# A change to a kernel

A Trainium2 kernel in raw Bass. Each change is traced through the code before it is run; then its result is given, and at the end why.

## The inputs

From the reference program:

~~~python
D_MODEL = 1024
BATCH = 1
SEQ = 512
DEPTH = 2
DEC_BATCH = 1
DEC_SEQ = 512
PAST_LEN = 128
GRID_W = 64
EPS = 1e-6
MLA_HEADS = 8
QK_NOPE = 64
QK_ROPE = 32
V_DIM = 64
Q_LORA = 256
KV_LORA = 256
ROPE_THETA = 10000.0
ATTN_BLOCK = 128
MLA_WIDTH = MLA_HEADS * V_DIM
NA_HEADS = 8
NA_DIM = 64
NA_WIN_H = 8
NA_WIN_W = 16
NA_WIDTH = NA_HEADS * NA_DIM
MIX0_WIDTH = MLA_WIDTH + NA_WIDTH
IN0_SIZES = (Q_LORA, KV_LORA, QK_ROPE, NA_WIDTH, NA_WIDTH, NA_WIDTH, MIX0_WIDTH)
IN0_WIDTH = sum(IN0_SIZES)
ML_HEADS = 4
ML_INNER = 2 * D_MODEL
ML_DIM = ML_INNER // ML_HEADS
ML_CONV = 5
QKV_BLOCK = 4
QKV_NB = ML_INNER // QKV_BLOCK
ML_CHUNK = 128
N_EVEN = (DEPTH + 1) // 2
N_ODD = DEPTH // 2
kernel_name = 'hybrid_mla_natten_mlstm_encoder'
~~~

The reference program's inputs, by name, type and shape:

~~~text
x_prompt: float32 [1, 512, 1024]
x_sample: float32 [1, 512, 1024]
c_prompt: float32 [1, 1024]
c_sample: float32 [1, 1024]
g_norm: float32 [2, 1024]
w_ada: float32 [2, 1024, 3072]
b_ada: float32 [2, 3072]
g_final: float32 [1024]
w_in0: float32 [1, 1024, 3104]
g_qlat: float32 [1, 256]
g_kvlat: float32 [1, 256]
w_uq: float32 [1, 256, 768]
w_ukv: float32 [1, 256, 1024]
na_rpb: float32 [1, 8, 15, 31]
w_out0: float32 [1, 1024, 1024]
w_in1: float32 [1, 1024, 4096]
conv_w: float32 [1, 5, 2048]
conv_b: float32 [1, 2048]
w_q: float32 [1, 512, 4, 4]
w_k: float32 [1, 512, 4, 4]
w_v: float32 [1, 512, 4, 4]
w_gate: float32 [1, 6144, 16]
b_gate: float32 [1, 16]
g_mh: float32 [1, 2048]
skip: float32 [1, 2048]
w_out1: float32 [1, 2048, 1024]
~~~

## The kernel

This version passes the check below. Parts that the changes do not touch are left out, as marked.

~~~python
from collections import namedtuple
import concourse.bass as bass
from concourse import mybir
F32 = mybir.dt.float32
F32R = mybir.dt.float32r
ALU = mybir.AluOpType
ACT = mybir.ActivationFunctionType
AX = mybir.AxisListType
P = 128
D = 1024
T = 512
G = 2
DC = D // P
TM = T // P
EPS = 1e-6
LAT = 256
HEADS = 8
NOPE, ROPE, VD = 64, 32, 64
QK = NOPE + ROPE
NA_D = 64
GRID_W = 64
ROWS = T // GRID_W
WIN_W = 16
# ... lines 24 to 33 left out
VA = dict(c=(0, 16), gn=(16, 32), bada=(32, 80), gfin=(80, 88), gq=(88, 90), gkv=(90, 92), convb=(92, 108))
# ... lines 35 to 42 left out
CONST_EARLY = CONST["perm"][0]
FOLD_QKV, FOLD_GATE, FOLD_BIF, FOLD_W = 0, 3 * 64, 3 * 64 + 3 * 16 * 16, 3 * 64 + 3 * 16 * 16 + 2
B_LAT, B_NAQK, B_NAV, B_KR = 0, 4, 12, 16
B_GATE, B_OUT0 = 17, 25
B_ZEARLY, B_XM, B_Z, B_OUT1 = 33, 35, 49, 65
B_END = 81
# ... lines 49 to 60 stand in the diff
    z_out0=128, z_out1=128, z_sg=16)
Group = namedtuple("Group", "a_sync a_gpsimd a_tensor a_scalar a_vector e_sync e_gpsimd e_tensor e_scalar e_vector act_split dve_split stream_weights"
                           " dve_h act_h n_square n_gpsimd n_tensor n_rstd fin_tensor fin_rstd fin_scale fin_out")
def out1_block(b):
    quad, n = divmod(b - B_OUT1, 8)
    return 4 * quad + n % 4, n // 4
def trunk(nc, xs, rows_in, fold_in, w_ada, blocks_in, up_q, up_kv, rpb_pad, const_in, out):
# ... lines 68 to 71 left out
    t2_masked = nc.dram_tensor("t2_masked", (HEADS, P, BANDS * GRID_W), F32, kind="Internal").ap()
    sems = {}
    def sem(name):
        if name not in sems:
            sems[name] = nc.alloc_semaphore(name)
        return sems[name]
# ... lines 78 to 80 left out
    def take(n, at=None):
        lo = free[0] if at is None else at
        if at is None:
            free[0] += (n + 7) // 8 * 8
        assert lo + n <= 53200, (lo, n)
        return nc.alloc_sbuf_tensor_at(f"at_{lo}_{n}", [P, n], F32, offset=arena_at + 4 * lo)[:, :]
    def chunks(ap, w):
        return ap.rearrange("p (c w) -> p c w", w=w)
    def take_r(name, n, at=None):
        lo = free[0] if at is None else at
        if at is None:
            free[0] += n
        assert lo + n <= 53200, (name, lo, n)
        return nc.alloc_sbuf_tensor_at(name, [P, n], F32R, offset=arena_at + 4 * lo)[:, :]
# ... lines 95 to 109 left out
    xT_lo = free[0]
    xT = chunks(take(DC * T), T)
# ... lines 112 to 119 left out
    acc_lo = free[0]
# ... lines 121 to 128 left out
    rows = chunks(take(2 * P), P)
    fold_src = take(FOLD_W)
    Araw = fold_src[:, FOLD_QKV:FOLD_GATE].rearrange("p (w c i) -> p w c i", w=3, i=4)
    wg = chunks(fold_src[:, FOLD_GATE:FOLD_BIF], 16)
    assert free[0] <= LAYER + 32 * T
    def pair(name, hi_at, lo_at, n=DC):
        return (chunks(take_r(name + "_hi", n * T, at=hi_at), T), chunks(take_r(name + "_lo", n * T, at=lo_at), T))
    W0 = LAYER
    N0 = W0 + 12 * T
    Q0 = N0 + 24 * T
    K0, V0 = Q0 + 8 * T, Q0 + 16 * T
    at_layer()
    uq = chunks(take(2 * 768), 768)
    kr = take(T)
    lat = chunks(take(4 * T), T)
    ukv = chunks(take(2 * 1024), 1024)
    assert free[0] <= N0
    Pt = take(8 * T, at=W0).rearrange("p (s u t) -> p s u t", s=4, t=T)
    T2 = chunks(take(2 * 896, at=W0 + 8 * T), 896)
    PT = [take(2 * T, at=at) for at in (V0 + 4 * T, V0 + 6 * T, N0 + 16 * T, N0 + 18 * T)]
    assert W0 + 8 * T + 2 * 896 <= N0
    sg_new = chunks(take(2 * T, at=V0), T)
    sg0 = chunks(take(2 * T, at=htmp_lo), T)
    otmp = [take(T, at=rstd_lo), take(T, at=acc_lo)]
    sq = chunks(take(2 * T, at=W0 + 4 * T), T)
    naq = pair("naq", N0, N0 + 4 * T, n=4)
    nak = pair("nak", N0 + 8 * T, N0 + 12 * T, n=4)
    def by_token(at):
        return take(4 * T, at=at).rearrange("p (m h d) -> p m h d", m=TM, h=HEADS)
# ... lines 158 to 165 stand in the diff
    navT = chunks(take(2 * T, at=htmp_lo), T)
    lsq = chunks(take(4 * T, at=N0 + 20 * T), T)
    ada_q = [take(2 * T, at=V0 + n * T) for n in (2, 9)]
    ada_rows = take(T, at=acc_lo)
    nsq = chunks(take(2 * T, at=N0 + 22 * T), T)
    nacc = take(T, at=V0)
    x_next = chunks(take(DC * T, at=V0 + T), T)
    y_rstd = take(T, at=V0)
    lnl = chunks(take(2 * T, at=V0 + 4 * T), T)
    lrs = chunks(take(2 * T, at=V0 + 6 * T), T)
    free[0] = V0 + 8 * T
# ... lines 177 to 179 left out
    h_A = pair("h_a", Q0, K0)
    o_hl = take_r("o_d", 2 * DC * T, at=Q0).rearrange("p (c s t) -> p s c t", s=2, t=T)
    o_D = (o_hl[:, 0], o_hl[:, 1])
    y_E = pair("y_e", N0, N0 + DC * T)
    at_layer()
    xm = chunks(take(IC * T), T)
    xc = chunks(take(IC * T), T)
    L1 = free[0]
    h_E = pair("h_e", L1, L1 + DC * T)
    free[0] = L1 + 2 * DC * T
    yconv = chunks(take(2 * T, at=free[0]), T)
    sq1 = chunks(take(2 * T, at=L1), T)
    u_H = pair("u_h", LAYER, LAYER + IC * T, n=IC)
    Vs = pair("v_g", L1, L1 + 4 * T, n=4)
    pts = pair("pt_g", L1 + 8 * T, L1 + 12 * T, n=4)
    kks = pair("kk_g", xT_lo, xT_lo + 4 * T, n=4)
    Dm = chunks(take(4 * T, at=L1 + 16 * T), T)
    gA = take(T, at=L1 + 20 * T)[0:8, :]
    xcs = pair("xc_g", L1 + 21 * T, L1 + 25 * T, n=4)
    sz = chunks(take(2 * T, at=L1 + 29 * T), T)
    assert L1 + 31 * T <= 53200
    Pn = chunks(take(4 * T, at=ring_lo + 2 * T), T)
# ... lines 202 to 213 left out
    def ps(n):
        return PS[n // 2][:, n % 2 * T:n % 2 * T + T]
# ... lines 216 to 229 left out
    def ada_part(p, k, q, n):
        col = 2 * DC * p + 4 * q
# ... lines 232 to 255 left out
    def ada_add(dve, p):
        dve.wait_ge(sem("ada_T"), p + 1)
        lo = VA["bada"][0] + 2 * DC * p
# ... lines 259 to 277 left out
                sp.dma_start(xT, xs[0]).then_inc(sem("xT_in"), 16)
# ... lines 279 to 325 left out
        act.wait_ge(sem("xT_in"), 16)
# ... lines 327 to 367 left out
    def group(g):
        def at(name, n):
            return PER_GROUP[name] * g + n
# ... lines 371 to 378 left out
                act.wait_ge(sem("blk_done"), n - PAIRS + 1)
# ... lines 380 to 427 left out
        def act_h(act, n, l, h, which=range(DC)):
# ... lines 429 to 431 left out
        def pe_project_two(pe, b, outs, src, h_use):
            steps = [(e, k) for k in range(DC - 2) for e in range(2)] + [(0, DC - 2), (0, DC - 1), (1, DC - 2), (1, DC - 1)]
            for e, k in steps:
# ... lines 435 to 440 left out
                if k == DC - 1:
                    last.then_inc(sem("blk_done"), 1)
        def pe_project(pe, b, out_ap, src):
# ... lines 444 to 447 left out
            last.then_inc(sem("blk_done"), 1)
# ... lines 449 to 452 left out
        def n_gpsimd(pool):
            for c in range(DC - 1):
# ... lines 455 to 457 left out
                else:
                    pool.wait_ge(sem("nx_add"), at("nx_add", c))
                    pool.tensor_tensor(nacc, nacc, nsq[:, c % 2], ALU.add).then_inc(sem("nx_add"), 1)
# ... lines 461 to 465 left out
        def n_rstd(act, bank):
            act.preload_act_table(ACT.Ln)
            act.wait_ge(sem("nx_ms"), at("nx_ms", 1))
            act.activation(rstd, ps(bank), ACT.Ln, bias=cst("eps"), scale=1.0 / D).then_inc(sem("nx_ln"), 1)
            act.wait_ge(sem("nx_ln"), at("nx_ln", 1))
            act.activation(rstd, rstd, ACT.Exp, scale=-0.5).then_inc(sem("rstd_done"), 1)
        def fin_tensor(pe, bank):
# ... lines 473 to 475 left out
            pe.matmul(ps(bank), cst("ones"), sq1[:, (DC - 1) % 2], start=False, stop=True).then_inc(sem("ms_full"), 1)
        def fin_rstd(act, bank):
            act.preload_act_table(ACT.Ln)
            act.wait_ge(sem("ms_full"), at("ms_full", 2))
            act.activation(y_rstd, ps(bank), ACT.Ln, bias=cst("eps"), scale=1.0 / D).then_inc(sem("fin_ms"), 1)
            act.wait_ge(sem("fin_ms"), at("fin_ms", 1))
            act.activation(y_rstd, y_rstd, ACT.Exp, scale=-0.5).then_inc(sem("fin_rs"), 1)
        def fin_scale(dve, j):
            dve.wait_ge(sem("fin_rs"), at("fin_rs", 1))
            dve.wait_ge(sem("x_gfin"), at("x_gfin", j + 1))
            dve.tensor_tensor(xT[:, j], xT[:, j], y_rstd, ALU.mult).then_inc(sem("fin_y"), 1)
        def fin_out(eng, j):
            eng.wait_ge(sem("fin_y"), at("fin_y", j + 1))
            eng.dma_start(out[g, j * P:(j + 1) * P, :], xT[:, j]).then_inc(sem("y_out"), 16)
        FIN_BANK = 6
        def a_sync(sp):
# ... lines 492 to 494 left out
            def bias_tables(h):
                if h < HEADS:
# ... lines 497 to 506 left out
            for b in range(B_OUT0):
                if b == 1:
                    if g == 0:
                        sp.wait_ge(sem("p_fold"), IC)
                    else:
                        sp.wait_ge(sem("blk_done"), B_END * g + 1)
                    latent_weights()
                if g == 0 and 5 <= b < 5 + 2 * (HEADS + 1) and b % 2:
                    bias_tables((b - 5) // 2)
                if g == 0 and b in ADA_AT and ADA_AT[b] + 1 < ADA_STEPS:
                    ada_load(sp, ADA_AT[b] + 1)
# ... lines 518 to 527 stand in the diff
                    sp.dma_start(sg_kept[c], sg_new[:, c % 2]).then_inc(sem(f"sg_out{c % 2}"), 16)
            if g == 0:
                sp.wait_ge(sem("t2_out"), at("t2_out", 16 * HEADS))
            for n in range(2):
                sp.wait_ge(sem(f"sg_out{n}"), at(f"sg_out{n}", 16 * (DC // 2)))
            stream_weights(sp, B_OUT0)
        def a_gpsimd(pool):
# ... lines 535 to 538 left out
            for h in range(HEADS):
                pool.wait_ge(sem(f"t2_raw{h % 2}"), at(f"t2_raw{h % 2}", 32 * (h // 2 + 1)))
                t = T2raw[:, h % 2].rearrange("p (e k) -> p e k", k=GRID_W)
                pool.tensor_tensor(t, t, band, ALU.add).then_inc(sem("t2_band"), 1)
        def a_tensor(pe):
            def token_major(c):
                if c == 0:
                    pe.wait_ge(sem("rstd_done"), at("rstd_done", 1))
                pe.wait_ge(sem("a_dve" if c % 2 else "a_act"), at("a_dve" if c % 2 else "a_act", 2 + c // 2 + 1))
                if c >= 2:
                    pe.wait_ge(sem("nav_out"), at("nav_out", c - 1))
                for m in range(TM):
                    last = pe.transpose(ps(7 if c % 2 else 4)[:, m * P:(m + 1) * P],
                                        navT[:, c % 2, m * P:(m + 1) * P], ident)
                last.then_inc(sem("nav_full"), 1)
            def bank_free(b):
                if b < B_NAQK:
                    pe.wait_ge(sem("a_dve" if b % 2 else "a_act"), at("a_dve" if b % 2 else "a_act", b // 2 + 1))
                elif b < B_NAV:
                    pe.wait_ge(sem("naqk_lo"), at("naqk_lo", b - B_NAQK + 1))
                elif b < B_KR:
                    pe.wait_ge(sem("a_dve" if b % 2 else "a_act"), at("a_dve" if b % 2 else "a_act", 2 + (b - B_NAV) // 2 + 1))
                elif b == B_KR:
                    pe.wait_ge(sem("kr_done"), at("kr_done", 1))
                else:
                    pe.wait_ge(sem("sg_done"), at("sg_done", b - B_GATE + 1))
            for b in range(B_OUT0):
                if b == B_NAQK + 4:
                    for n in range(2):
                        if n == 1 and g:
                            pe.wait_ge(sem("fin_ms"), g)
                        pe.wait_ge(sem("lat_sq"), at("lat_sq", 2 * (n + 1)))
                        for c in range(2):
                            last = pe.matmul(ps(5 + n), cst("ones"), lsq[:, 2 * n + c], start=(c == 0), stop=(c == 1))
                        last.then_inc(sem("lat_ms"), 1)
# ... lines 574 to 590 left out
                if g == 0:
# ... lines 592 to 594 left out
                    if b == B_NAV + 1:
                        pe.wait_ge(sem("lat_ln"), at("lat_ln", 2))
# ... lines 597 to 599 left out
        def a_vector(dve):
            for b in range(B_OUT0):
                if b < B_NAQK and b % 2:
                    dve.wait_ge(sem("blk_done"), at("blk_done", b + 1))
                    dve.tensor_copy(lat[:, b], ps(b % 4)).then_inc(sem("a_dve"), 1)
                if b == B_NAV + 3:
                    for n, rs in enumerate((lrs[:, 0], lrs[:, 1])):
                        dve.wait_ge(sem("lat_rstd"), at("lat_rstd", n + 1))
# ... lines 608 to 611 left out
                if B_NAV <= b < B_KR and b % 2:
                    dve.wait_ge(sem("blk_done"), at("blk_done", b + 1))
                    dve.tensor_copy(navT[:, (b - B_NAV) % 2], ps(b % 4)).then_inc(sem("a_dve"), 1)
                if B_NAQK <= b < B_NAV:
                    n = b - B_NAQK
                    dve.wait_ge(sem("naqk_hi"), at("naqk_hi", n + 1))
                    o = (naq if n < 4 else nak)
                    if n < 4:
                        dve.scalar_tensor_tensor(naq[1][:, n], ps(b % 4), NA_D ** -0.5, naq[0][:, n].bitcast(F32),
                                                 ALU.mult, ALU.subtract).then_inc(sem("naqk_lo"), 1)
                    else:
                        dve.tensor_tensor(nak[1][:, n - 4], ps(b % 4), nak[0][:, n - 4].bitcast(F32), ALU.subtract)\
                            .then_inc(sem("naqk_lo"), 1)
# ... lines 625 to 636 left out
        def a_scalar(act):
            def nav_evict(c):
                act.wait_ge(sem("nav_full"), at("nav_full", c + 1))
                act.activation(nav[:, :, 2 * c:2 * c + 2], ps(7 if c % 2 else 4).rearrange("p (m h d) -> p m h d", m=TM, h=2),
                               ACT.Copy).then_inc(sem("nav_out"), 1)
            for b in range(B_OUT0):
                if b == 3 and g:
                    groups[g - 1].fin_rstd(act, FIN_BANK)
                if b == B_NAQK + 2:
                    for c in range(4):
                        act.wait_ge(sem("a_dve" if c % 2 else "a_act"), at("a_dve" if c % 2 else "a_act", c // 2 + 1))
                        act.activation(lsq[:, c], lat[:, c], ACT.Square).then_inc(sem("lat_sq"), 1)
                if b == B_NAV:
                    for n in range(2):
                        act.wait_ge(sem("lat_ms"), at("lat_ms", n + 1))
                        act.activation(lnl[:, n], ps(5 + n), ACT.Ln, bias=cst("eps"), scale=1.0 / LAT)\
                            .then_inc(sem("lat_ln"), 1)
                    for n in range(2):
                        act.wait_ge(sem("lat_ln"), at("lat_ln", n + 1))
                        act.activation(lrs[:, n], lnl[:, n], ACT.Exp, scale=-0.5).then_inc(sem("lat_rstd"), 1)
                if b < B_NAQK and b % 2 == 0:
                    act.wait_ge(sem("blk_done"), at("blk_done", b + 1))
                    act.activation(lat[:, b], ps(b % 4), ACT.Copy).then_inc(sem("a_act"), 1)
                if B_NAQK <= b < B_NAV:
                    n = b - B_NAQK
                    act.wait_ge(sem("blk_done"), at("blk_done", b + 1))
                    if n < 4:
                        act.activation(naq[0][:, n], ps(b % 4), ACT.Copy, scale=NA_D ** -0.5).then_inc(sem("naqk_hi"), 1)
                    else:
                        act.activation(nak[0][:, n - 4], ps(b % 4), ACT.Copy).then_inc(sem("naqk_hi"), 1)
                if B_NAV <= b < B_KR and b % 2 == 0:
                    act.wait_ge(sem("blk_done"), at("blk_done", b + 1))
                    act.activation(navT[:, (b - B_NAV) % 2], ps(b % 4), ACT.Copy).then_inc(sem("a_act"), 1)
                if b == B_KR:
                    act.wait_ge(sem("blk_done"), at("blk_done", b + 1))
                    act.activation(kr[0:32, :], ps(b % 4)[0:32], ACT.Copy).then_inc(sem("kr_done"), 1)
                if b >= B_GATE:
                    c = b - B_GATE
                    act.wait_ge(sem("blk_done"), at("blk_done", b + 1))
# ... lines 676 to 681 left out
                if B_NAV + 2 <= b < B_NAV + 2 + TM:
                    nav_evict(b - B_NAV - 2)
        QS = QK ** -0.5
        J_KR, J_QPE, J_QN, J_QR, J_KN, J_END = 0, 1, 3, 7, 9, 13
        def b_bank(n):
            return ps((n + 4) % 8 if n < 8 else n - 8)
        def b_scalar(act):
            for n in range(2):
                act.wait_ge(sem("b_full"), at("b_full", J_QPE + n + 1))
# ... lines 691 to 702 stand in the diff
        def b_vector(dve):
            if g == 0:
                dve.wait_ge(sem("const_in"), 16)
            dve.wait_ge(sem("b_full"), at("b_full", J_KR + 1))
# ... lines 707 to 727 stand in the diff
                pool.wait_ge(sem(f"sg_out{n}"), at(f"sg_out{n}", 16 * (DC // 2)))
            pool.tensor_tensor(t0[0:32, 2], kr[0:32, :], cst("cos", 32), ALU.mult).then_inc(sem("b_t0"), 1)
            for k in range(2):
                pool.wait_ge(sem("b_act"), at("b_act", k + 1))
                pool.tensor_tensor(t0[:, k], qpe[:, k], cst("cos"), ALU.mult).then_inc(sem("b_t0"), 1)
        def b_tensor(pe):
# ... lines 734 to 736 left out
            perm0 = CONST["perm"][0]
            for n in range(J_END):
                o = b_bank(n)
                if g == 0 and n == TURN_BANK[2] - 4:
                    pe.wait_ge(sem("mod_set"), 5)
# ... lines 742 to 748 stand in the diff
                    pe.wait_ge(sem("b_t1"), at("b_t1", 1))
                if n == J_KR:
                    last = pe.matmul(o[0:32], const[0:32, perm0:perm0 + 32], kr[0:32, :], start=True, stop=True)
                elif J_QR <= n < J_KN:
                    pe.wait_ge(sem("b_act"), at("b_act", n - J_QR + 1))
                    last = pe.matmul(o, cst("perm"), qpe[:, n - J_QR], start=True, stop=True)
                else:
                    for k in range(2):
                        if n < J_QN:
                            q0 = 512 + (n - J_QPE) * P
                            l, x = uq[:, k, q0:q0 + P], lat[:, k]
                        elif n < J_QR:
                            l, x = uq[:, k, (n - J_QN) * P:(n - J_QN + 1) * P], lat[:, k]
                        else:
                            l, x = ukv[:, k, (n - J_KN) * P:(n - J_KN + 1) * P], lat[:, 2 + k]
                        last = pe.matmul(o, l, x, start=(k == 0), stop=(k == 1))
                last.then_inc(sem("b_full"), 1)
        HALVES = 2 * HEADS * 2
        def attention_pair(j):
            quad, e = divmod(j, 2)
            return 2 * (quad // 2) + e, quad % 2
        LT, LV, LO = 3, 4, 5
        MLA_END = HALVES // 2
        def s_bank(j):
            return 2 * (j % 2)
        V_BANK = (6, 7, 6, 7)
        def c_sync(sp):
            def bias(h):
                if h >= 2:
                    sp.wait_ge(sem("c_max"), at("c_max", MLA_END + 4 * ((h - 2) // 2) + 2 + h % 2 + 1))
                sp.dma_start(T2[:, h % 2], t2_masked[h]).then_inc(sem(f"t2_in{h % 2}"), 16)
            def gate(c):
# ... lines 781 to 787 stand in the diff
            sp.wait_ge(sem("b_v"), at("b_v", TM))
            for h in range(2):
# ... lines 790 to 801 stand in the diff
                    last = pe.matmul(ps(V_BANK[m]), lat[:, 2 + k, m * P:(m + 1) * P], ukv[:, k, 512:1024],
# ... lines 803 to 823 stand in the diff
                n = (u - HEADS) // 2
                if j == MLA_END:
                    pe.wait_ge(sem("c_exp"), at("c_exp", j))
                else:
                    pe.wait_ge(sem("c_max"), at("c_max", j))
                for m in range(2):
                    col = (2 * half + m) * P
                    for s, (a, b) in enumerate(((0, 0), (0, 1), (1, 0))):
                        for e in range(2):
                            r = 64 * e
                            last = pe.matmul(ps(s_bank(j + e) + m), naq[a][r:r + 64, n, col:col + P], nak[b][r:r + 64, n],
                                             start=(s == 0), stop=(s == 2))
                            if m == 1 and s == 2:
                                last.then_inc(sem("c_s"), 1)
            def turn(j):
# ... lines 839 to 845 stand in the diff
                        for e in range(2):
# ... lines 847 to 867 stand in the diff
            for i in range(HALVES + LV):
                if i < MLA_END:
                    score_pair(i)
                    if i < TM:
                        latent_values(i)
                elif i < HALVES and i % 2 == 0:
                    score_quad(i)
                if LT <= i < HALVES + LT:
                    turn(i - LT)
# ... lines 877 to 883 stand in the diff
                    out0(pe, j, k)
            for j in range(2, DC):
                for k in range(DC):
                    out0(pe, j, k)
        def c_vector(dve):
            def lo_o(c):
                dve.wait_ge(sem("d_hi"), at("d_hi", c + 1))
                dve.tensor_tensor(o_D[1][:, c], otmp[c % 2], o_D[0][:, c].bitcast(F32), ALU.subtract).then_inc(sem("d_o"), 1)
            for i in range(HALVES + 7):
                if i >= 8 and i % 4 == 0:
                    c = i // 4 - 2
                    dve.wait_ge(sem("c_pv"), at("c_pv", 4 * c + 4))
                    dve.wait_ge(sem(f"sg_in{c % 2}"), at(f"sg_in{c % 2}", 16 * (c // 2 + 1)))
                    dve.tensor_tensor(otmp[c % 2], ps(6 + c % 2), sg0[:, c % 2], ALU.mult).then_inc(sem("d_tmp"), 1)
# ... lines 898 to 903 left out
                if i < HALVES:
                    u, half = attention_pair(i)
                    dve.wait_ge(sem("c_s"), at("c_s", i + 1))
                    if u < HEADS:
                        dve.tensor_reduce(nmx[:, 2 * i:2 * i + 2], ps2(i % 2).rearrange("p (e t) -> p e t", e=2), AX.X,
                                          ALU.max, negate=True).then_inc(sem("c_max"), 1)
                    else:
                        h = u - HEADS
                        if half == 0:
                            dve.wait_ge(sem(f"t2_in{h % 2}"), at(f"t2_in{h % 2}", 16 * (h // 2 + 1)))
                        dve.wait_ge(sem("c_t"), at("c_t", 2 * (i - 3)))
                        for e in range(2):
                            col = 6 - 2 * (2 * half + e)
                            bias = T2[:, h % 2].rearrange("p (e k) -> p e k", k=GRID_W)[:, col:col + ROWS, ::-1]
                            last = dve.tensor_tensor_reduce(chunks(Pt[:, i % 4, e], GRID_W),
                                                            chunks(ps(s_bank(i) + e), GRID_W), bias, -1.0, 3.0e38,
                                                            ALU.add, ALU.min, nmx[:, 2 * i + e:2 * i + e + 1])
                        last.then_inc(sem("c_max"), 1)
                if LT <= i < HALVES + LT:
                    j = i - LT
                    dve.wait_ge(sem("c_t"), at("c_t", 2 * j + 2))
                    if j >= 4:
                        dve.wait_ge(sem("c_pv"), at("c_pv", j - 3))
                    dve.tensor_copy(PT[j % 4][:, T:2 * T], ps(5)).then_inc(sem("c_pd"), 1)
        def c_scalar(act):
            for i in range(HALVES + LO + 1):
                if i >= 9 and i % 4 == 1:
                    c = i // 4 - 2
                    act.wait_ge(sem("d_tmp"), at("d_tmp", c + 1))
                    act.activation(o_D[0][:, c], otmp[c % 2], ACT.Copy).then_inc(sem("d_hi"), 1)
                if i < TM:
                    act.wait_ge(sem("b_vf"), at("b_vf", i + 1))
                    act.activation(vmla[:, i], ps(V_BANK[i]).rearrange("p (h d) -> p h d", d=VD), ACT.Copy).then_inc(sem("b_v"), 1)
                if LT <= i < HALVES + LT:
                    j = i - LT
                    act.wait_ge(sem("c_t"), at("c_t", 2 * j + 1))
                    if j >= 4:
                        act.wait_ge(sem("c_pv"), at("c_pv", j - 3))
                    act.activation(PT[j % 4][:, 0:T], ps(4), ACT.Copy).then_inc(sem("c_pa"), 1)
                if i < HALVES:
                    u = attention_pair(i)[0]
                    act.wait_ge(sem("c_max"), at("c_max", i + 1))
                    if i == 3:
                        act.wait_ge(sem("b_vf"), at("b_vf", TM))
                    if i >= 4:
                        act.wait_ge(sem("c_t"), at("c_t", 2 * (i - 3)))
                    for e in range(2):
# ... lines 951 to 954 left out
                        else:
                            last = act.activation(Pt[:, i % 4, e], Pt[:, i % 4, e], ACT.Exp, bias=nmx[:, n:n + 1],
                                                  scale=-1.0, accum_out=rsum[:, n:n + 1])
# ... lines 958 to 966 left out
        def out0(pe, j, k):
# ... lines 968 to 978 left out
            if k == DC - 1:
                last.then_inc(sem("blk_done"), 1)
        def d_tensor(pe):
            for c in range(2):
# ... lines 983 to 996 left out
                        pe_mean_square(pe, 1, MS_BANK, sq)
                last.then_inc(sem("blk_done"), 1)
        def d_vector(dve):
            dve.wait_ge(sem("shl"), at("shl", 1))
            dve.tensor_tensor(shl[:, :, 1], mod[:, 1, 0:DC, g], shl[:, :, 0].bitcast(F32), ALU.subtract).then_inc(sem("shl"), 1)
# ... lines 1002 to 1008 stand in the diff
                    dve_split(dve, B_OUT0 + j + PAIRS)
                dve.wait_ge(sem("y_hi"), at("y_hi", j + 1))
                dve.scalar_tensor_tensor(y_E[1][:, j], xT[:, j], scl[:, 1, j, g:g + 1], y_E[0][:, j].bitcast(F32),
                                         ALU.mult, ALU.subtract).then_inc(sem("y_lo"), 1)
            dve_split(dve, B_OUT0 + DC - 1 + PAIRS)
        def d_scalar(act):
            for j in range(DC):
# ... lines 1016 to 1018 left out
                act.activation(y_E[0][:, j], xT[:, j], ACT.Copy, scale=scl[:, 1, j, g:g + 1]).then_inc(sem("y_hi"), 1)
                if j >= 2:
                    act.wait_ge(sem("sq_added"), at("sq_added", j - 1))
                act.activation(sq[:, j % 2], xT[:, j], ACT.Square).then_inc(sem("sq_done"), 1)
            act_split(act, B_OUT0 + DC - 1 + PAIRS)
        def d_sync(sp):
            stream_weights(sp, B_ZEARLY)
            sp.wait_ge(sem("x_upd"), at("x_upd", DC))
            sp.dma_start(x_kept, xT.rearrange("p c w -> p (c w)")).then_inc(sem("x_out"), 16)
# ... lines 1028 to 1042 left out
        def pe_first_two(pe):
            for e, part in ((0, range(6)), (1, range(4)), (0, (6, 7)), (1, range(4, DC))):
# ... lines 1045 to 1050 left out
                if k == DC - 1:
                    last.then_inc(sem("blk_done"), 1)
        def act_up(act):
            act.preload_act_table(ACT.Ln)
            act.wait_ge(sem("ms_full"), at("ms_full", 1))
            act.activation(rstd, ps(MS_BANK), ACT.Ln, bias=cst("eps"), scale=1.0 / D).then_inc(sem("ln_done"), 1)
            act.wait_ge(sem("ln_done"), at("ln_done", 1))
            act.activation(rstd, rstd, ACT.Exp, scale=-0.5).then_inc(sem("rstd_done"), 1)
# ... lines 1059 to 1067 left out
            for c in range(IC):
                act.wait_ge(sem("blk_done"), at("blk_done", B_XM + c + 1))
                act.activation(xm[:, c], up_bank(c), ACT.Copy).then_inc(sem("e_xm"), 1)
# ... lines 1071 to 1076 left out
        def dve_up(dve):
# ... lines 1078 to 1080 left out
            dve.wait_ge(sem("blk_done"), at("blk_done", B_ZEARLY + 2))
            dve.tensor_reduce(zb, ps(Z_BANK + 2)[:, 0:4].rearrange("p (e s) -> p e s", s=2), AX.X, ALU.add).then_inc(sem("z_bias"), 1)
            for c in range(2):
                dve.wait_ge(sem("blk_done"), at("blk_done", B_ZEARLY + c + 1))
                dve.tensor_tensor(sz[:, c], ps(Z_BANK + c), rstd, ALU.mult).then_inc(sem("z_norm"), 1)
            for c in range(IC):
# ... lines 1087 to 1092 left out
                for n, t in enumerate((0, 1, 3, 4)):
                    d = t - 2
                    lo, hi = max(0, -d), T - max(0, d)
# ... lines 1096 to 1230 left out
        def e_tensor(pe):
# ... lines 1232 to 1313 left out
            def out1(b):
                j, half = out1_block(b)
# ... lines 1316 to 1325 left out
                last.then_inc(sem("blk_done"), 1)
# ... lines 1327 to 1365 left out
        def e_scalar(act):
# ... lines 1367 to 1378 left out
            def decay(h, i):
# ... lines 1380 to 1385 left out
                for d in range(2):
# ... lines 1387 to 1390 left out
                    lo, hi = (0, i * P) if d == 0 else ((i + 1) * P, T)
                    if hi > lo:
                        act.activation(sl[:, lo:hi], Abc[:, d, lo:hi], ACT.Exp, bias=a).then_inc(sem("g_D"), 1)
            def normalise(h, m):
                act.wait_ge(sem("g_rs"), at("g_rs", 4 * h + m + 1))
                act.activation(xm[:, h * HC + m], ps(4 + m), ACT.Identity, bias=hrs[:, 4 + m:5 + m],
                               scale=hrs[:, m:m + 1]).then_inc(sem("g_hn"), 1)
# ... lines 1398 to 1413 left out
                act.wait_ge(sem("blk_done"), at("blk_done", B_Z + c + 1))
# ... lines 1415 to 1462 left out
            for b in range(B_TAIL + 1, B_END):
# ... lines 1464 to 1477 left out
                j, half = out1_block(b)
# ... lines 1479 to 1485 left out
        def e_vector(dve):
# ... lines 1487 to 1533 left out
            def weights(h, i):
# ... lines 1535 to 1538 left out
                for d in range(2):
                    lo, hi = reach(d, i)
# ... lines 1541 to 1551 left out
                lo, hi = i * P, (i + 1) * P
# ... lines 1553 to 1637 left out
            for b in range(B_TAIL + 2, B_END):
# ... lines 1639 to 1644 left out
                j, half = out1_block(b)
                if half:
                    dve.wait_ge(sem("blk_done"), at("blk_done", b + 1))
# ... lines 1648 to 1662 left out
            sp.wait_ge(sem("y_out"), 16 * DC * G)
# ... lines 1664 to 1690 left out
def constants():
# ... lines 1692 to 1711 left out
    col, key = np.arange(P)[:, None] % GRID_W, np.arange(GRID_W)[None, ::-1]
    lo = np.clip(col - WIN_W // 2, 0, GRID_W - WIN_W)
# ... lines 1714 to 1741 left out
def blocks(w_in0, w_out0, w_in1, w_out1):
# ... lines 1743 to 1746 left out
    for b in range(B_END):
# ... lines 1748 to 1763 left out
        else:
            j, half = out1_block(b)
# ... lines 1766 to 1780 left out
def padded(rpb):
    import numpy as np
    c = np.zeros((HEADS * RPB_R, PADW), np.float32)
    lo = GRID_W - WIN_W
# ... lines 1785 to 1806 left out
~~~

## The check

Each version is built for the chip and then run in the instruction-level simulator with its race detector on. The run must end, and the outputs must be finite and agree with the reference within bounds. A version can fail by a data race, a semaphore race, a deadlock, NaN or inf, wrong values, a read of memory that it has not written, or a refusal by the build. The simulator fills memory that was never written with NaN and refuses most reads of bytes that still belong to an earlier tile.

## Change 1, to the kernel above

~~~diff
--- before.py
+++ after.py
@@ -49,12 +49,12 @@
 SLOTS = 3
 PAIRS = 2
 PER_GROUP = dict(
-    a_act=4, a_dve=4, b_act=10, b_full=13, b_kn=8, b_kpe=1, b_kpes=7, b_qr=8, b_t0=3, b_t1=3, b_v=4, b_vf=4, blk_done=81,
+    a_act=4, a_dve=4, b_act=10, b_full=13, b_lo=8, b_rope_hi=4, b_rope_lo=3, b_rs=3, b_t0=3, b_t1=3, b_v=4, b_vf=4, blk_done=81,
     c_exp=32, c_max=32, c_nrm=32, c_pa=32, c_pd=32, c_pv=32, c_ri=32, c_s=32, c_t=64, d_hi=8, d_o=8, d_tmp=8, e_conv=80, e_xc=16,
     e_xm=16, f_colc=2, f_dve=9, f_pe=3, f_row=4, f_sc=4, fin_ms=1, fin_rs=1, fin_y=8, g_Am=8, g_D=56, g_P=32, g_Pn=16,
     g_ab=128, g_ar=16, g_dve=80, g_fac=32, g_hn=16, g_kf=16, g_kh=16, g_kk=16, g_mv=16, g_num=16, g_ph=16, g_pt=16, g_rs=16,
     g_s=16, g_skx=16, g_t=16, g_tr=16, g_u=16, g_v=16, g_vf=16, g_vh=16, g_xh=16, g_xs=16, h_hi=16, h_lo=16, h_scaled=16,
-    kr_done=1, lat_ln=2, lat_ms=2, lat_rstd=2, lat_sq=4, ln_done=1, ms_full=2, naqk_hi=8, naqk_lo=8, nav_full=4, nav_out=4,
+    kr_done=1, lat_ln=2, lat_ms=2, lat_rstd=2, lat_sq=4, ln_done=1, ms_full=2, naqk_hi=8, qr_in=384, naqk_lo=8, nav_full=4, nav_out=4,
     nx_add=7, nx_ln=1, nx_ms=1, nx_sq=8, rstd_done=2, sg_done=8, sg_in0=64, sg_in1=64, sg_out0=64, sg_out1=64, shl=2,
     sq_added=14, sq_done=16, t2_band=8, t2_in0=64, t2_in1=64, t2_out=128, t2_raw0=128, t2_raw1=128, u_hi=16, u_lo=16, u_z=16,
     up_in=32, w_lo=81, x_back=16, x_gfin=8, x_out=16, x_upd=16, y_hi=8, y_lo=8, z_bias=1, z_in0=128, z_in1=128, z_norm=2,
@@ -158,8 +158,12 @@
     nav = by_token(N0 + 20 * T)
     vmla = by_token(V0)
     T2raw = chunks(take(2 * 896, at=N0 + 16 * T), 896)
-    qcat = chunks(take(8 * T, at=Q0), T)
-    kcat = chunks(take(8 * T, at=K0), T)
+    qn_hl = take_r("qn_s", 8 * T, at=Q0).rearrange("p (n s t) -> p s n t", s=2, t=T)
+    qn = (qn_hl[:, 0], qn_hl[:, 1])
+    kn = pair("kn", K0, K0 + 4 * T, n=4)
+    qrope = pair("qrope", V0 + 6 * T, N0 + 16 * T, n=2)
+    qr3 = chunks(take_r("qr3", 8 * T, at=xT_lo), T)
+    kr3 = take_r("kr3", T, at=V0 + 9 * T)
     t0 = chunks(take(3 * T, at=V0), T)
     t1 = chunks(take(3 * T, at=V0 + 3 * T), T)
     qpe = chunks(take(2 * T, at=htmp_lo), T)
@@ -518,10 +522,6 @@
                 stream_weights(sp, b + 1)
                 if g and 5 <= b < 5 + DC:
                     groups[g - 1].fin_out(sp, b - 5)
-                if g and 15 <= b < 15 + DC:
-                    if b == 15:
-                        sp.wait_ge(sem("y_out"), 16 * DC * g)
-                    sp.dma_start(xT[:, b - 15], xs[g, :, b - 15]).then_inc(sem("xT_in"), 16)
                 if b >= B_GATE:
                     c = b - B_GATE
                     sp.wait_ge(sem("sg_done"), at("sg_done", c + 1))
@@ -691,12 +691,17 @@
                 act.activation(qpe[:, n], b_bank(J_QPE + n), ACT.Copy, scale=QS).then_inc(sem("b_act"), 1)
             for p in range(4):
                 act.wait_ge(sem("b_full"), at("b_full", J_QN + p + 1))
-                for e in range(2):
-                    act.activation(qcat[0:64, 2 * p + e], b_bank(J_QN + p)[64 * e:64 * e + 64], ACT.Copy, scale=QS)\
-                        .then_inc(sem("b_act"), 1)
-            act.wait_ge(sem("b_kpe"), at("b_kpe", 1))
-            for h in range(1, HEADS):
-                act.activation(kcat[64:96, h], kcat[64:96, 0], ACT.Copy).then_inc(sem("b_kpes"), 1)
+                act.activation(qn[0][:, p], b_bank(J_QN + p), ACT.Copy, scale=QS).then_inc(sem("b_act"), 1)
+                if p == 1:
+                    act.wait_ge(sem("b_rs"), at("b_rs", 1))
+                    for lo in (0, 2 * ROPE):
+                        act.activation(kr3[lo:lo + ROPE], t0[0:ROPE, 2], ACT.Copy).then_inc(sem("b_rope_hi"), 1)
+            for k in range(2):
+                act.wait_ge(sem("b_rs"), at("b_rs", 2 + k))
+                act.activation(qrope[0][:, k], t0[:, k], ACT.Copy).then_inc(sem("b_rope_hi"), 1)
+            for p in range(4):
+                act.wait_ge(sem("b_full"), at("b_full", J_KN + p + 1))
+                act.activation(kn[0][:, p], b_bank(J_KN + p), ACT.Copy).then_inc(sem("b_act"), 1)
             if g == 0:
                 act.wait_ge(sem("mod_set"), MOD_SET)
             act.activation(shl[:, :, 0], mod[:, 1, 0:DC, g], ACT.Copy).then_inc(sem("shl"), 1)
@@ -707,21 +712,27 @@
             dve.tensor_tensor(t1[0:32, 2], b_bank(J_KR)[0:32], cst("sin", 32), ALU.mult).then_inc(sem("b_t1"), 1)
             dve.wait_ge(sem("b_t1"), at("b_t1", 1))
             dve.wait_ge(sem("b_t0"), at("b_t0", 1))
-            dve.tensor_tensor(kcat[64:96, 0], t0[0:32, 2], t1[0:32, 2], ALU.add).then_inc(sem("b_kpe"), 1)
+            dve.tensor_tensor(t0[0:32, 2], t0[0:32, 2], t1[0:32, 2], ALU.add).then_inc(sem("b_rs"), 1)
+            for p in range(4):
+                dve.wait_ge(sem("b_act"), at("b_act", 2 + p + 1))
+                dve.scalar_tensor_tensor(qn[1][:, p], b_bank(J_QN + p), QS, qn[0][:, p].bitcast(F32), ALU.mult, ALU.subtract)\
+                    .then_inc(sem("b_lo"), 1)
+                if p == 2:
+                    dve.wait_ge(sem("b_rope_hi"), at("b_rope_hi", 1))
+                    dve.tensor_tensor(kr3[ROPE:2 * ROPE], t0[0:ROPE, 2], kr3[0:ROPE].bitcast(F32), ALU.subtract)\
+                        .then_inc(sem("b_rope_lo"), 1)
             for k in range(2):
                 dve.wait_ge(sem("b_full"), at("b_full", J_QR + k + 1))
                 dve.tensor_tensor(t1[:, k], b_bank(J_QR + k), cst("sin"), ALU.mult).then_inc(sem("b_t1"), 1)
-            for h in range(HEADS):
-                k, lo = h // 4, 32 * (h % 4)
                 dve.wait_ge(sem("b_t1"), at("b_t1", 2 + k))
                 dve.wait_ge(sem("b_t0"), at("b_t0", 2 + k))
-                dve.tensor_tensor(qcat[64:96, h], t0[lo:lo + 32, k], t1[lo:lo + 32, k], ALU.add)\
-                    .then_inc(sem("b_qr"), 1)
+                dve.tensor_tensor(t0[:, k], t0[:, k], t1[:, k], ALU.add).then_inc(sem("b_rs"), 1)
+            for k in range(2):
+                dve.wait_ge(sem("b_rope_hi"), at("b_rope_hi", 2 + k + 1))
+                dve.tensor_tensor(qrope[1][:, k], t0[:, k], qrope[0][:, k].bitcast(F32), ALU.subtract).then_inc(sem("b_rope_lo"), 1)
             for p in range(4):
-                dve.wait_ge(sem("b_full"), at("b_full", J_KN + p + 1))
-                for e in range(2):
-                    dve.tensor_copy(kcat[0:64, 2 * p + e], b_bank(J_KN + p)[64 * e:64 * e + 64])\
-                        .then_inc(sem("b_kn"), 1)
+                dve.wait_ge(sem("b_act"), at("b_act", 6 + p + 1))
+                dve.tensor_tensor(kn[1][:, p], b_bank(J_KN + p), kn[0][:, p].bitcast(F32), ALU.subtract).then_inc(sem("b_lo"), 1)
         def b_gpsimd(pool):
             pool.wait_ge(sem("b_full"), at("b_full", J_KR + 1))
             for n in range(2):
@@ -742,7 +753,7 @@
                 if n == 4:
                     pe.wait_ge(sem("sg_done"), at("sg_done", DC))
                 if 8 <= n < 11:
-                    pe.wait_ge(sem("b_act"), at("b_act", 2 + 2 * (n - 4 - J_QN + 1)))
+                    pe.wait_ge(sem("b_lo"), at("b_lo", n - 4 - J_QN + 1))
                 elif n == 11:
                     pe.wait_ge(sem("b_t1"), at("b_t1", 2))
                 elif n == 12:
@@ -781,7 +792,17 @@
                 if c >= 2:
                     sp.wait_ge(sem("d_tmp"), at("d_tmp", c - 1))
                 sp.dma_start(sg0[:, c % 2], sg_kept[c]).then_inc(sem(f"sg_in{c % 2}"), 16)
-            sp.wait_ge(sem("b_qr"), at("b_qr", HEADS))
+            if g:
+                sp.wait_ge(sem("y_out"), 16 * DC * g)
+            for k in range(2):
+                for part in range(3):
+                    if part == 0:
+                        sp.wait_ge(sem("b_rope_hi"), at("b_rope_hi", 2 + k + 1))
+                    if part == 2:
+                        sp.wait_ge(sem("b_rope_lo"), at("b_rope_lo", 1 + k + 1))
+                    for h in range(4):
+                        sp.dma_start(qr3[ROPE * part:ROPE * (part + 1), 4 * k + h].bitcast(F32), qrope[part // 2][ROPE * h:ROPE * (h + 1), k].bitcast(F32))\
+                            .then_inc(sem("qr_in"), 16)
             for c in range(2):
                 gate(c)
             sp.wait_ge(sem("b_full"), at("b_full", J_END))
@@ -790,12 +811,18 @@
                 bias(h)
             for c in range(2, 5):
                 gate(c)
+            sp.wait_ge(sem("c_s"), at("c_s", MLA_END))
+            sp.dma_start(xT, xs[g]).then_inc(sem("xT_in"), 16)
             for h in range(2, HEADS):
                 bias(h)
                 if h % 2:
                     gate(5 + (h - 3) // 2)
         def c_tensor(pe):
             def latent_values(m):
+                if m == 0:
+                    pe.wait_ge(sem("b_act"), at("b_act", 2))
+                if m == 1:
+                    pe.wait_ge(sem("b_lo"), at("b_lo", 1))
                 if m >= 2:
                     pe.wait_ge(sem("b_v"), at("b_v", m - 1))
                 for k in range(2):
@@ -803,21 +830,26 @@
                                      start=(k == 0), stop=(k == 1))
                 last.then_inc(sem("b_vf"), 1)
             def score_pair(j):
-                u, half = attention_pair(j)
+                n, m = divmod(j, TM)
                 if j == 0:
-                    pe.wait_ge(sem("b_qr"), at("b_qr", HEADS))
-                    pe.wait_ge(sem("b_kpes"), at("b_kpes", HEADS - 1))
-                    pe.wait_ge(sem("b_act"), at("b_act", 2 + HEADS))
+                    pe.wait_ge(sem("b_t1"), at("b_t1", 3))
+                    pe.wait_ge(sem("b_rope_hi"), at("b_rope_hi", 2))
+                    pe.wait_ge(sem("b_rope_lo"), at("b_rope_lo", 1))
                 if j == 1:
-                    pe.wait_ge(sem("b_kn"), at("b_kn", 6))
-                if half == 0:
-                    pe.wait_ge(sem("b_kn"), at("b_kn", u // 2 * 2 + 2))
+                    pe.wait_ge(sem("b_lo"), at("b_lo", 4 + 3))
+                if m == 0:
+                    pe.wait_ge(sem("b_lo"), at("b_lo", 4 + n + 1))
                 if j >= 2:
                     pe.wait_ge(sem("c_exp"), at("c_exp", j - 1))
+                col = m * P
+                for s, (a, b) in enumerate(((0, 0), (0, 1), (1, 0))):
+                    for e in range(2):
+                        r = 64 * e
+                        pe.matmul(ps(s_bank(j) + e), qn[a][r:r + 64, n, col:col + P], kn[b][r:r + 64, n], start=(s == 0), stop=False)
+                if m == 0 and n % 2 == 0:
+                    pe.wait_ge(sem("qr_in"), at("qr_in", 192 * (n // 2 + 1)))
                 for e in range(2):
-                    m = 2 * half + e
-                    last = pe.matmul(ps(s_bank(j) + e), qcat[0:QK, u, m * P:(m + 1) * P], kcat[0:QK, u],
-                                     start=True, stop=True)
+                    last = pe.matmul(ps(s_bank(j) + e), qr3[0:3 * ROPE, 2 * n + e, col:col + P], kr3[0:3 * ROPE], start=False, stop=True)
                 last.then_inc(sem("c_s"), 1)
             def score_quad(j):
                 u, half = attention_pair(j)
@@ -839,7 +871,7 @@
                 pe.wait_ge(sem("c_nrm"), at("c_nrm", j + 1))
                 for q in range(2):
                     if j == 0:
-                        pe.wait_ge(sem("b_kn"), at("b_kn", HEADS))
+                        pe.wait_ge(sem("b_lo"), at("b_lo", 8))
                     if j >= 1:
                         pe.wait_ge(sem("c_pd" if q else "c_pa"), at("c_pd" if q else "c_pa", j))
                     for s in (2 * q, 2 * q + 1):
@@ -847,21 +879,33 @@
                             col = 2 * P * (s % 2) + P * e
                             last = pe.transpose(ps(4 + q)[:, col:col + P], Pt[:, j % 4, e, s * P:(s + 1) * P], ident)
                     last.then_inc(sem("c_t"), 1)
+            def values_of_pair(j):
+                n, m = divmod(j, TM)
+                if j == 0:
+                    pe.wait_ge(sem("b_v"), at("b_v", TM))
+                if m == 0 and n >= 2:
+                    pe.wait_ge(sem("d_tmp"), at("d_tmp", n - 1))
+                pe.wait_ge(sem("c_pa"), at("c_pa", j + 1))
+                for s in range(TM):
+                    if s == 2:
+                        pe.wait_ge(sem("c_pd"), at("c_pd", j + 1))
+                    for e in range(2):
+                        col = 2 * P * s + P * e
+                        last = pe.matmul(ps(6 + n % 2)[64 * e:64 * e + 64, P * m:P * (m + 1)], vmla[:, s, 2 * n + e],
+                                         PT[j % 4][:, col:col + P], start=(s == 0), stop=(s == TM - 1))
+                last.then_inc(sem("c_pv"), 1)
             def values_of_two(j):
                 u, half = attention_pair(j)
                 n = u // 2
-                if j == 1:
-                    pe.wait_ge(sem("b_v"), at("b_v", TM))
-                if half == 0 and n >= 2:
+                if half == 0:
                     pe.wait_ge(sem("d_tmp"), at("d_tmp", n - 1))
-                v = vmla if u < HEADS else nav
                 pe.wait_ge(sem("c_pa"), at("c_pa", j + 1))
                 for s in range(TM):
                     if s == 2:
                         pe.wait_ge(sem("c_pd"), at("c_pd", j + 1))
                     for e in range(2):
                         last = pe.matmul(ps(6 + n % 2)[64 * e:64 * e + 64, 2 * P * half:2 * P * half + 2 * P],
-                                         v[:, s, (2 * n + e) % HEADS], PT[(j - 1 + e) % 4][:, 2 * P * s:2 * P * s + 2 * P],
+                                         nav[:, s, (2 * n + e) % HEADS], PT[(j - 1 + e) % 4][:, 2 * P * s:2 * P * s + 2 * P],
                                          start=(s == 0), stop=(s == TM - 1))
                         if s == TM - 1:
                             last.then_inc(sem("c_pv"), 1)
@@ -877,7 +921,9 @@
                 if i == HALVES + LV - 1:
                     for k in range(3):
                         out0(pe, 0, k)
-                if i >= LV and i % 2:
+                if LV <= i < MLA_END + LV:
+                    values_of_pair(i - LV)
+                elif i >= LV and i % 2:
                     values_of_two(i - LV)
             for j, part in ((0, range(3, 7)), (1, range(3)), (0, (7,)), (1, range(3, DC))):
                 for k in part:
@@ -1002,7 +1048,7 @@
             for j in range(DC):
                 dve.wait_ge(sem("blk_done"), at("blk_done", B_OUT0 + j + 1))
                 if j == 0:
-                    dve.wait_ge(sem("xT_in"), 16 + 16 * DC * g)
+                    dve.wait_ge(sem("xT_in"), 16 + 16 * (g + 1))
                 dve.scalar_tensor_tensor(xT[:, j], ps(j % 4), mod[:, 0, 16 + j, g:g + 1], xT[:, j], ALU.mult, ALU.add)\
                     .then_inc(sem("x_upd"), 1)
                 if j < DC - 1:
~~~

### Trace

**1. Hunks in order.**
- PER_GROUP: b_kn, b_kpe, b_kpes and b_qr go; b_lo=8, b_rope_hi=4, b_rope_lo=3, b_rs=3 and qr_in=384 come.
- Buffers: qcat and kcat give way to qn (Q0, 8T), kn (K0, 8T), qrope hi (V0+6T, 2T), qrope lo (N0+16T, 2T), qr3 (over all of xT, 8T) and kr3 (V0+9T, T).
- a_sync: the per-chunk xT reload goes.
- b_scalar and b_vector: hi/lo splits of q, k and the ropes.
- b_tensor: bank reuse waits on b_lo.
- c_sync: 24 DMAs qrope to qr3 on qr_in; xT reload after c_s.
- c_tensor: score_pair and values_of_pair take two heads per j; waits renamed.
- d_vector: xT_in threshold becomes 16+16*(g+1).

**2. Does phase B deadlock or miscount?** ACT's b_act increments are 2 for qpe, 4 for qn and 4 for kn, which is 10. DVE's b_lo is 4+4. For b_rs, DVE's kr add makes 1, and the k=0 and k=1 adds make 2 and 3. For b_rope_hi, kr3's two copies make 1 and 2, and qrope makes 3 and 4. For b_rope_lo, kr3 is 1 and qrope is 2 and 3. ACT at p=1 waits b_rs 1, which needs b_t0 1 and b_t1 1, both issued before DVE's p loop. DVE at p=2 waits b_rope_hi 1, which ACT gives after p=1. No cycle appears, and the totals equal the constants.

**3. Are the B banks reused safely?** b_bank(8)=ps(0) was n=4, which is qn p=1. The wait `n - 4 - J_QN + 1` is 2, and b_lo 2 is DVE's last read of it. n=9 and n=10 give b_lo 3 and 4. n=11 uses ps(3), which was n=7, and b_t1 2 covers that. latent_values(0) uses ps(6), which was n=2, and waits b_act 2. latent_values(1) uses ps(7), which was n=3, and waits b_lo 1. score_pair(0) uses ps(0) and ps(1): b_t1 3 frees n=8 and b_lo 5 frees n=9. j=1 uses ps(2) and ps(3), freed by b_lo 7. The turn in ps(4) waits b_lo 8. All of these close.

**4. Is the arithmetic right?** kr3 holds hi, lo, hi at partitions 0, 32 and 64. qr3's parts are hi, hi, lo through `qrope[part // 2]`. The 96-row product is hi·hi + hi·lo + lo·hi. The qn matmuls give the same three terms, with QS in both hi and lo. Bank s_bank(j)+e gets start at s=0, and the 96-row matmul closes the group. The two 64-row tiles write different banks. Each operand has at most 128 stationary and 512 moving columns. kr3's subtract reads two inputs that both start at partition 0.

**5. Does the value side match?** j=4n+m. The turn places head e at column 2P*s+P*e, and values_of_pair reads exactly P columns there, into `ps(6 + n % 2)[64 * e:64 * e + 64, P * m:P * (m + 1)]`. The two heads occupy different quadrants. Per the Trainium skill's PSUM page, a start clears written-bits over the bank and those quadrants but not data, and earlier m groups are finished, so their sums stay. c_pv gets 16 from this function and 16 from values_of_two, 32 in all. The DVE wait 4c+4 still marks pair c finished. n=2 (j=8, PE trip 12) waits d_tmp 1, which DVE makes at trip 8 from c_pv 4.

**6. Is xT safe to borrow?** For g=1, `sp.wait_ge(sem("y_out"), 16 * DC * g)` covers the earlier output stores. The reload follows c_s 16, so every qr3 matmul is done. xT_in counts 16 at the start, 32 after g=0 and 48 after g=1. The d_vector wait asks 32 and 48. gate(4), ahead of the reload, waits d_tmp 3, made at DVE trip 16 from c_pv 12, so SP does not stall the loop. The o_D writes over qn pair c come after d_tmp c+1, past its scores.

**7. Does qrope lo overlap pending T2raw stores at g=0?** N0+16T also holds T2raw, whose last stores leave at b=19 and b=21. Printed lines show only SP waiting for t2_out in full. The bias_tables body and the opening of b_tensor are left out, so this stays undecided.

**8. Can `qr_in` ≥ 192 be met by the wrong DMAs?** SP issues, for k=0, three parts of four heads, 12 DMAs of 16 = 192. It then goes straight on to k=1. The only waits between are `b_rope_hi` 4 and `b_rope_lo` 3, which ACT and DVE supply; neither is a wait on qr_in. So k=1's 12 DMAs are in flight with k=0's, on the same semaphore. PE at j=0 waits 192*(0//2+1)=192 and then reads qr3 heads 0 and 1.

Is the SP queue a FIFO in completion? The Trainium skill's DMA page says completion is not FIFO per issuing engine. It also says two DMAs in flight sharing one semaphore can let an earlier threshold pass before the first has landed. On HWDGE a DMA over fewer than 16 engines even posts its unused increments at once. For example, 11 of the k=0 copies plus one k=1 copy give 192 with one head missing. No line closes this: the wait can be met by different increments. The later wait at j=8 for 384 is the full total and is sound.

**9. A second consequence.** PT[1] occupies V0+6T..V0+8T, which is qrope hi. At trip 4, ACT and DVE write its two halves after c_t 4 and c_t 3; j=1 < 4, so no c_pv wait applies. The k=1 DMAs read V0+7T, and their completion is first awaited by PE at j=8. Could PE's wait at j=0 cover them? It asks only 192. So DVE's `tensor_copy(PT[j % 4][:, T:2 * T], ps(5))` for j=1 is unordered with the DMA read of qrope[0][:, 1]. PT[2] over qrope lo at trip 5 has the same gap. This is a data race even if the queue were FIFO.

**10. Operand legality of qr3.** Both DMA sides are bitcast to F32, so no cast is asked of SP's queue. The Trainium skill does not say whether a builder accepts float32r matmul operands filled this way; it is left as a small risk.

**11. Weighing.** The early threshold on qr_in is met first, at score_pair(0) of group 0, and it holds on every schedule, because nothing orders the k=1 increments after that wait. The overwrite of qrope by PT[1] comes later, at trip 4. The forecast is a semaphore race on qr_in, with a data race as the nearest alternative.

Verdict before the run: it fails with a semaphore race (chance of passing: 7 in 100).

### Result

The version failed with a semaphore race.

~~~text
SemaphoreRace: PE (I-2869) waits for semaphore $129 qr_in >= 192, which can be met by SP (I-347) (incremented it to 16), SP (I-348) (incremented it to 32), SP (I-349) (incremented it to 48), SP (I-350) (incremented it to 64), SP (I-351) (incremented it to 80), SP (I-352) (incremented it to 96), SP (I-353) (incremented it to 112), SP (I-354) (incremented it to 128), SP (I-356) (incremented it to 144), SP (I-357) (incremented it to 160), SP (I-358) (incremented it to 176), SP (I-359) (incremented it to 192) and also by SP (I-351) (incremented it to 80), SP (I-352) (incremented it to 96), SP (I-353) (incremented it to 112), SP (I-354) (incremented it to 128), SP (I-356) (incremented it to 144), SP (I-357) (incremented it to 160), SP (I-358) (incremented it to 176), SP (I-359) (incremented it to 192), SP (I-361) (incremented it to 208), SP (I-362) (incremented it to 224), SP (I-363) (increme
~~~

## Trying a fix

Step 8 found it: PE's wait I-2869 for qr_in >= 192 can count increments from k=1 copies such as I-361 instead of earlier k=0 copies (the message is cut after I-363). Step 9's overwrite of qrope by PT[1] and PT[2] is also ordered if all 24 copies are awaited before turn(1), so one wait for 384 at j=0 serves both.

~~~diff
--- before.py
+++ after.py
@@ -847,6 +847,6 @@
                         r = 64 * e
                         pe.matmul(ps(s_bank(j) + e), qn[a][r:r + 64, n, col:col + P], kn[b][r:r + 64, n], start=(s == 0), stop=False)
-                if m == 0 and n % 2 == 0:
-                    pe.wait_ge(sem("qr_in"), at("qr_in", 192 * (n // 2 + 1)))
+                if j == 0:
+                    pe.wait_ge(sem("qr_in"), at("qr_in", 384))
                 for e in range(2):
                     last = pe.matmul(ps(s_bank(j) + e), qr3[0:3 * ROPE, 2 * n + e, col:col + P], kr3[0:3 * ROPE], start=False, stop=True)
~~~

384 is the group's whole total, so no copy can be missing, and group 1's copies follow the y_out wait. The c_t increments come after PE's wait, which orders the PT writes in qrope. SP needs only b_rope_hi 4 and b_rope_lo 3 from phase B, so no cycle appears. What remains is a hidden fault: pending T2raw stores under qrope lo, a left-out use of xT_in, or a left-out buffer under kr3. A pass is likelier than not. Chance of passing: 77 in 100.

The patched version passed the check.

The pass confirms that one wait for the full 384 closes the race on `qr_in`; it was not run on a chip. It cures the fault. It gives up the overlap of the k=1 copies with the first score pairs, which the placement of `PT[1]` and `PT[2]` over `qrope` allows only in part. With `PT[1]` and `PT[2]` left over `qrope`, a split into two semaphores would also need the k=1 copies awaited before `c_vector` writes those tiles' second halves, for example by DVE itself or by PE before the `c_t` increment that DVE waits for.

## Why change 1 failed

A wait for part of a semaphore's total names no particular copies unless the remaining increments are ordered after the wait, or after the increments that it counts. The Trainium skill's DMA page gives the reason: completion is not FIFO per issuing engine, and DMAs in flight on one semaphore can fill each other's count. Stale reads were seen on trn2 that way, so a run on a chip could read stale data too. Before the change no DMA moved the query ropes: DVE wrote them straight into `qcat`, and PE waited for all eight `b_qr` increments.

The trace in hindsight. The forecast was right, by the right cause. Step 8 decided it. Step 9 misassigns two waits: "ACT and DVE write its two halves after c_t 4 and c_t 3"; for j=1 ACT waits `2 * j + 1` = 3 and DVE `2 * j + 2` = 4. Its data race still follows from the code, though the message does not report it. The patched version lacks it without moving a buffer: PE waits for all 24 copies at j=0, before any `c_t` increment that lets ACT or DVE write `PT[1]` or `PT[2]`. Step 7 rested on left-out lines. As the patched version keeps both low parts from `N0 + 16 * T` on, over `T2raw`, that doubt is settled for the checker. So is step 10's on the float32r bitcasts, and so are the forecast's doubts on `xT_in` and on the place of `kr3`.

To carry over. When a change issues two batches of DMAs on one semaphore and a consumer waits for the first batch's share, check whether anything holds back the second batch until that wait has passed or the first batch has completed; if not, the partial count does not name the first batch's copies. Check also that the batches' source buffers are not reused before the copies out of them are known to be complete.
